# A change to a kernel

A Trainium2 kernel in raw Bass. Each change is traced through the code before it is run; then its result is given, and at the end why.

## The inputs

From the reference program:

~~~python
D_MODEL = 1024
BATCH = 1
SEQ = 512
DEPTH = 1
ATTN_HEAD_DIM = 64
ATTN_WIDTH = D_MODEL // 2
ATTN_HEADS = ATTN_WIDTH // ATTN_HEAD_DIM
GLA_HEADS = 4
GLA_VAL_WIDTH = D_MODEL // 2
GLA_KEY_WIDTH = GLA_VAL_WIDTH // 2
GLA_DK = GLA_KEY_WIDTH // GLA_HEADS
GLA_DV = GLA_VAL_WIDTH // GLA_HEADS
GLA_GATE_RANK = 16
GLA_TAU = 16.0
GLA_CHUNK = 64
MIX_WIDTH = ATTN_WIDTH + GLA_VAL_WIDTH
IN_SPLITS = (ATTN_WIDTH, ATTN_WIDTH, ATTN_WIDTH,
             GLA_KEY_WIDTH, GLA_KEY_WIDTH, GLA_VAL_WIDTH, GLA_VAL_WIDTH, 2 * GLA_GATE_RANK)
IN_WIDTH = sum(IN_SPLITS)
DILATED_BRANCHES = ((128, 1), (512, 4), (2048, 16))
HALF_SPAN = 64
T5_BUCKETS = 32
T5_MAX_DISTANCE = 1024
NEG_INF = -1e30
N_EXPERTS = 32
TOP_K = 4
D_FF = D_MODEL
SWIGLU_LIMIT = 7.0
SWIGLU_ALPHA = 1.702
MOE_BLOCK = 128
NORM_EPS = 1e-5
kernel_name = "hybrid_dilated_attn_gla_moe_encoder"
_drawn_inputs = setup_inputs
def setup_inputs(seed: int = 0) -> dict:
    key = jax.random.key(seed)
    ks = jax.random.split(key, 20)
    f32 = jnp.float32
    nrm = lambda k, shape, s: jax.random.normal(k, shape, f32) * s
    return {
        "x": nrm(ks[0], (BATCH, SEQ, D_MODEL), 1.0),
        "norm1_g": 1.0 + nrm(ks[1], (DEPTH, D_MODEL), 0.02),
        "w_in": nrm(ks[2], (DEPTH, D_MODEL, IN_WIDTH), D_MODEL ** -0.5),
        "rel_bias": nrm(ks[3], (T5_BUCKETS, ATTN_HEADS), 0.5),
        "gla_wg_fwd": nrm(ks[4], (DEPTH, GLA_GATE_RANK, GLA_KEY_WIDTH), GLA_GATE_RANK ** -0.5),
        "gla_bg_fwd": nrm(ks[5], (DEPTH, GLA_KEY_WIDTH), 0.1),
        "gla_wg_bwd": nrm(ks[6], (DEPTH, GLA_GATE_RANK, GLA_KEY_WIDTH), GLA_GATE_RANK ** -0.5),
        "gla_bg_bwd": nrm(ks[7], (DEPTH, GLA_KEY_WIDTH), 0.1),
        "gla_norm_g": 1.0 + nrm(ks[8], (DEPTH, GLA_VAL_WIDTH), 0.02),
        "w_out": nrm(ks[9], (DEPTH, MIX_WIDTH, D_MODEL), MIX_WIDTH ** -0.5),
        "norm2_g": 1.0 + nrm(ks[10], (DEPTH, D_MODEL), 0.02),
        "router_w": nrm(ks[11], (DEPTH, D_MODEL, N_EXPERTS), D_MODEL ** -0.5),
        "router_b": nrm(ks[12], (DEPTH, N_EXPERTS), 0.01),
        "moe_w1": nrm(ks[13], (DEPTH, N_EXPERTS, D_MODEL, 2 * D_FF), D_MODEL ** -0.5),
        "moe_b1": nrm(ks[14], (DEPTH, N_EXPERTS, 2 * D_FF), 0.01),
        "moe_w2": nrm(ks[15], (DEPTH, N_EXPERTS, D_FF, D_MODEL), D_FF ** -0.5),
        "moe_b2": nrm(ks[16], (DEPTH, N_EXPERTS, D_MODEL), 0.01),
        "final_g": 1.0 + nrm(ks[17], (D_MODEL,), 0.02),
    }
def setup_inputs(seed=0):
    import zlib
    import numpy as np
    out = dict(_drawn_inputs(seed))
    spreads = {}
    factors = {'moe_b1': 8.0, 'moe_b2': 8.0, 'final_g': 2.874}
    for name, (base, spread) in spreads.items():
        noise = np.random.default_rng([zlib.crc32(name.encode()), seed]).standard_normal(out[name].shape)
        drawn = base * np.exp(spread * noise) if base else spread * noise
        out[name] = __import__('jax').numpy.asarray(drawn.astype(out[name].dtype))
    for name, factor in factors.items():
        out[name] = (out[name] * factor).astype(out[name].dtype)
    return out
~~~

## The kernel

This version passes the check below. Parts that the changes do not touch are left out, as marked.

~~~python
from contextlib import ExitStack
import numpy as np
import concourse.bass as bass
from concourse import mybir
F32 = mybir.dt.float32
I32 = mybir.dt.int32
U32 = mybir.dt.uint32
ALU = mybir.AluOpType
ACT = mybir.ActivationFunctionType
AX = mybir.AxisListType
P = 128
D, SEQ = 1024, 512
NT, NK = SEQ // P, D // P
# ... lines 14 to 22 left out
E, TOPK, FF = 32, 4, 1024
NF = FF // P
LIMIT, ALPHA = 7.0, 1.702
SLOTS = 96
GR = 32
NG = SLOTS // GR
NJ = P // GR
THR = (SEQ - 1) // SLOTS
MAXO = SEQ * TOPK // (SLOTS + 1)
# ... lines 32 to 37 left out
TW = SEQ + 3 * P
CI, CU, CO, CIO = 0, 128, 256, 384
CTH = CIO + E
CTK = CTH + THR
CJ = CTK + NT
CSN = CJ + 1
NCF = CSN + SLOTS
V1, V2, VB, VG, NV = 0, 8, 16, 20, 24
def ranks_of_slots():
    i = np.arange(SLOTS)
    return GR * (i // GR) + 8 * (i % 4) + i % GR // 4
def shape_constants():
# ... lines 50 to 55 left out
    cf[:, CTH:CTK] = SLOTS * np.arange(1, THR + 1)
    cf[:, CTK:CJ] = NJ * (P * np.arange(NT)[None, :] + p[:, None] - PAD)
# ... lines 58 to 80 left out
def pre_jobs():
# ... lines 82 to 101 left out
    for t in range(NT):
        jobs += [(("at", t, par), "v") for par in range(2)] + [(("go", t), "v")]
# ... lines 104 to 113 left out
    for t in range(NT):
        if t:
            late += [(("xT", t - 1, 0), "a"), (("xT", t - 1, 1), "v"), (("lgp", t - 1), "a"), (("lg", t - 1), "v")]
# ... lines 117 to 119 left out
        if t == NT - 1:
            late += [(("xT", t, 0), "a")]
        late += [(("wo", t, 1), "v")]
    late += [(("xT", NT - 1, 1), "v"), (("lg", NT - 1), "v"), (("rank", NT - 1), "v")]
# ... lines 124 to 127 left out
    jobs += [(("tab",), "v", 7), (("rep",), "v", order[(ring + 3) % 7])]
    return jobs
def encoder_block(nc, x, norm1_g, norm2_g, bg_f, bg_b, gla_g, w_in, rel_bias, wg_f, wg_b, w_out, router_w, router_b,
                  w1, b1, w2, b2, final_g, const_f, const_late, const_i, const_rel, out):
    ctx = ExitStack()
    def sem(name):
        return ctx.enter_context(nc.semaphore(name))
    SIZE = 53208
    RING = 40960
    mem = ctx.enter_context(nc.sbuf_tensor("mem", [P, SIZE], F32))
    def view(at, *shape, parts=P, dt=F32):
        n = int(np.prod(shape))
        assert at + n <= SIZE
        a = mem[0:parts, at:at + n]
        if dt is not F32:
            a = a.bitcast(dt)
        if len(shape) == 2:
            a = a.rearrange("p (a b) -> p a b", a=shape[0])
        if len(shape) == 3:
            a = a.rearrange("p (a b c) -> p a b c", a=shape[0], b=shape[1])
        if len(shape) == 4:
            a = a.rearrange("p (a b c d) -> p a b c d", a=shape[0], b=shape[1], c=shape[2])
        return a
    W1 = [view(16384 * q, NK, 2 * FF) for q in range(2)]
    W2 = view(32768, NF, D)
    wA, wB, wC, wD = 0, 4096, 8192, 12288
    o_nt, o_qk, o_qd, o_kd, o_ks, o_gqk = 16384, 20480, 24576, 26624, 28672, 30720
# ... lines 155 to 158 left out
    XN = view(o_qk, NT, D)
    QK = view(o_qk, NK, SEQ)
    OS = [QK[:, s, :] for s in (0, 1, 2, 4)]
    QD, KD, KS = view(o_qd, 4, 512), view(o_kd, 4, 512), view(o_ks, 4, 512)
    RELF, OH = view(o_kd, REL, parts=HA), view(o_kd + REL, REL, parts=33)
    VRW, RX = view(o_ks, P, parts=NV), view(o_ks + P, HA, parts=33)
    GQ, GK = view(o_gqk, 2, SEQ), view(o_gqk + 1024, 2, SEQ)
    KN = view(o_gqk, 4, NT, P)
    GO = view(o_gqk, NT, 512)
    MIX = view(o_ks, 2, NT, NK // 2, P)
    gA, gB = view(o_ga, 4, 512), view(o_gb, 4, 512)
    ST = view(o_ga, 4, NCH, DV)
    GV = view(o_gv, NT, 512)
    gT_, AB = view(o_gt, 4, 512), view(o_gt, 4, 512)
    WARM = view(o_gt, 512)
    AB_PARTS = AB.rearrange("p q (f d c) -> p q f d c", f=2, d=2)
# ... lines 175 to 197 stand in the diff
    HB = view(o_l, NG, 2 * FF // NJ)
    SGM = view(o_l + 1536, NG, FF // NJ)
    ACTV = view(o_l + 2304, NG, FF // NJ)
    YB = view(o_l + 2304, NG, D // NJ)
    ATT = view(o_l + 3072, NG, NF, GR)
    o_t = RING + 4096
    TB = view(o_t, 4, TW)
# ... lines 205 to 211 stand in the diff
    OH0 = [view(at + 2 * COLS * (t % NG) + 2 * E + SLOTS * (t // NG), SLOTS) for t in range(NT)]
    SEL = [view(at + 2 * COLS * g + 2 * E + 2 * SLOTS, P) for g in range(NG)]
    TAB = view(at, NG, COLS, 2)
    TABI = view(take(2 * NG * COLS), NG, COLS, 2, dt=I32)
    T96 = view(take(2 * E), 2 * E, parts=SLOTS)
    CMP = view(take(E * THR), E, THR)
    NB, BE = view(take(E), E), view(take(E), E)
    PAIR = view(take(HALF), HALF, parts=GR)
    BLK = view(take(2), 2, parts=GR)
    PN, PN2, PNE, PNL, FULL, FULL2, FIRST, SHIFT = (view(take(1), 1, parts=GR) for _ in range(8))
    REST, OF, OM, OU, UNKNOWN, USED = (view(take(2), 2, parts=GR) for _ in range(6))
    YN = view(o_t + 2048, NG, D // NJ)
    z = o_t + 2048
# ... lines 225 to 228 left out
    assert z + 544 <= o_t + 3072
    assert at <= o_t + 4 * TW + 2048, at
    at = o_t + 4 * TW + 2048
    o_av = o_t + 4 * TW
# ... lines 233 to 238 left out
    G2Q = view(o_zt, D // NJ)
    B1Q, B1T = view(o_wg, 2 * FF // NJ), view(o_zt, 2 * FF // NJ)
    B2Q, B2T = view(o_gz, D // NJ), view(o_t + 1536, D // NJ)
    CF = view(take(NCF), NCF)
# ... lines 243 to 249 left out
    mx4, den4, rden = (view(take(16), 4, NT) for _ in range(3))
    MX = view(take(NT * 8), NT, 8)
    IX = view(take(NT * 8), NT, 8, dt=U32)
    IXF = view(take(NT * TOPK), NT, TOPK)
    GT = view(take(NT * TOPK), NT, TOPK)
    g4 = view(take(NT), NT)
    RA = view(take(NT * TOPK), NT * TOPK)
    CJI = view(take(1), 1, dt=I32)
    RB = view(take(E), E)
    held = view(take(3 + NG + NT), 3 + NG + NT)
# ... lines 260 to 265 stand in the diff
    PAY, PAYI = view(o_pay, NT, TOPK, 2), view(o_pay, NT, TOPK, 2, dt=I32)
    DST = view(take(NT * TOPK), NT * TOPK, dt=I32)
    OVC = view(take(TOPK * THR), TOPK, THR)
    OV, SA, NO = (view(take(TOPK), TOPK) for _ in range(3))
    EMAP = view(take(64), 64, parts=1, dt=I32)
    CMAP = view(take(64), 64, parts=1, dt=I32)
    PAIRS = view(take(3), 3, parts=1, dt=I32)
    assert at <= o_ci + 2 * P, at
    XF = view(0, NT, D)
    FG = view(4096, D)
    JUNKF = view(5120, D)
    OHL, ROW = view(6144, NG, SEQ), view(6144 + NG * SEQ, SEQ)
    ident = CF[:, CI:CI + P]
    ones = CF[:, CO:CO + P]
    above = CF[:, CU:CU + P]
    thr = CF[:, CTH:CTH + THR].unsqueeze(1)
    banks = ctx.enter_context(nc.psum_tensor("banks", [P, 8 * 512], F32))
    bank = [banks[:, 512 * i:512 * (i + 1)] for i in range(8)]
    WIDE = banks[:, 1024:3072].rearrange("p (j n) -> p j n", j=NJ)[:, :, 0:D // NJ]
    rel_d = nc.dram_tensor("rel_d", [HA, REL], F32)
    hn_d = nc.dram_tensor("hn_d", [SEQ, D], F32)
    sum_d = nc.dram_tensor("sum_d", [SEQ * NJ, D // NJ], F32)
    tab_d = nc.dram_tensor("tab_d", [SLOTS * OV_COLS, 2], I32)
    jobs = pre_jobs()
    index = {name: j for j, (name, _, _) in enumerate(jobs)}
    emptied, before = [], []
    count, last = {"v": 0, "a": 0}, {}
    for j, (_, e, b) in enumerate(jobs):
# ... lines 294 to 299 left out
    def bank_of(name):
        return bank[jobs[index[name]][2]]
    def wait_empty(eng, *names):
        most = {}
        for n in names:
            j = index[n]
            most[jobs[j][1]] = max(most.get(jobs[j][1], 0), emptied[j])
        for e, v in most.items():
            eng.wait_ge(bank_empty[e], v)
    def wait_full(eng, name):
        eng.wait_ge(bank_full, index[name] + 1)
    s_ident, s_const, s_vec, s_oh, s_rel, s_wg = (sem(n) for n in (
# ... lines 312 to 318 stand in the diff
    ch_v, ch_a = sem("vector_chain"), sem("scalar_chain")
    s_var, s_sq, s_sd = sem("variance_ready"), sem("squares_summed"), sem("root_taken")
    s_xn = sem("x_normalized")
    s_ln, s_b, s_gd, s_ex, s_k = (sem(n) for n in (
        "gate_log_ready", "decay_sum_ready", "decay_rest_ready", "decay_exp_ready", "decayed_ready"))
    s_sig0 = sem("out_gate_sigmoid")
    s_zero = sem("score_buffer_zero")
    s_abs = sem("chunk_scores_added")
    s_os = sem("gla_out_ready")
    s_neg, s_p, s_rd, s_pn = (sem(n) for n in (
# ... lines 329 to 331 left out
    s_hx, s_hn, s_hst = sem("x_by_norm2_ready"), sem("h_ready"), [sem(f"h{t}_stored") for t in range(NT)]
    s_dt, s_exg, s_exr = sem("choices_ready"), sem("top_logits_ready"), sem("top_exp_ready")
    s_rhs, s_tabm = sem("table_operands_ready"), sem("table_tile_added")
# ... lines 335 to 337 left out
    s_w1 = [[sem(f"w1_{'ab'[q]}{k}_loaded") for k in range(NK // 2)] for q in range(2)]
# ... lines 339 to 341 left out
    s_xt = sem("xt_ready")
# ... lines 343 to 362 left out
    def _(sp):
        def load_x(t):
            sp.dma_start(X[:, t, :], x[t * P:(t + 1) * P, :]).then_inc(s_x[t], 16)
# ... lines 366 to 377 left out
        sp.dma_start(CF[:, P:NCF], const_f[:, P:NCF]).then_inc(s_const, 16)
        sp.dma_start(CIt, const_i).then_inc(s_const, 16)
        load_win("ak", OFF_AK)
        load_win("gv", OFF_GV)
        wait_full(sp, ("gqk", 3))
        load_win("av", OFF_AV)
        wait_full(sp, ("aq", 3))
        load_win("go", OFF_GO)
        wait_full(sp, ("o", NT - 1, 1))
        wout = w_out.rearrange("(k p) n -> p k n", p=P)
        for f in range(2):
# ... lines 389 to 405 stand in the diff
            sp.dma_start(G2Q[GR * j:GR * (j + 1), :], bass.AP(norm2_g.tensor, j * (D // NJ), [[0, GR], [1, D // NJ]])).then_inc(s_g2q, 16)
        for g in range(NG):
            sp.dma_start(SEL[g], const_late[:, g * P:(g + 1) * P]).then_inc(s_sel, 16)
        sp.wait_ge(s_tz, 16)
        sp.dma_start(B1Q[::GR, :], b1[0, :].rearrange("(j n) -> j n", j=NJ)).then_inc(s_b1, 16)
        sp.dma_start(B2Q[::GR, :], b2[0, :].rearrange("(j n) -> j n", j=NJ)).then_inc(s_b2, 16)
        rows = sum_d.ap().rearrange("(t p j) n -> t p (j n)", p=P, j=NJ)
        for t in range(NT):
            wait_full(sp, ("wo", t, 1))
            quarter = slice(512 * t, 512 * (t + 1))
            sp.dma_start(W1[1][:, NK - 2:NK, quarter],
                         w1[1].rearrange("(p k) n -> p k n", k=NK)[:, NK - 2:NK, quarter]).then_inc(s_w1[1][NK // 2 - 1], 16)
            if t == NT - 1:
                static_w2(0, 0)
            sp.wait_ge(s_hn, t + 1)
            sp.dma_start(hn_d[t * P:(t + 1) * P, :], HN[t % 2]).then_inc(s_hst[t], 16)
            sp.dma_start(rows[t], X[:, t, :]).then_inc(s_acc0, 16)
# ... lines 423 to 429 stand in the diff
            sp.dma_start(W1[q][:, 2 * k:2 * k + 2, :],
                         w1[bass.ds(e, 1), :, :].rearrange("e (p k) n -> (e p) k n", k=NK)[:, 2 * k:2 * k + 2, :]
                         ).then_inc(s_w1[q][k], 16)
        def load_w2(f, e):
            sp.dma_start(W2[:, 4 * f:4 * f + 4, :],
                         w2[bass.ds(e, 1), :, :].rearrange("e (p f) n -> (e p) f n", f=NF)[:, 4 * f:4 * f + 4, :]
                         ).then_inc(s_w2[f], 16)
        def reload(i, q, place):
            e1 = sp.value_load(EMAP[0:1, bass.ds(2 * i + (q + 1), 1)], min_val=0, max_val=E - 1)
            e2 = sp.value_load(EMAP[0:1, bass.ds(2 * i + (q + 2), 1)], min_val=0, max_val=E - 1)
# ... lines 440 to 457 left out
        sp.dma_start(ROW, bass.AP(const_rel.tensor, 33 * REL, [[0, P], [1, SEQ]])).then_inc(s_row, 16)
        sp.dma_start(FG, bass.AP(final_g.tensor, 0, [[0, P], [1, D]])).then_inc(s_fg, 16)
        e1 = sp.value_load(EMAP[0:1, bass.ds(2 * pairs + 1, 1)], min_val=0, max_val=E - 1)
# ... lines 461 to 471 left out
    def _(pe):
        done = [0]
        def begin(name):
# ... lines 475 to 477 left out
            return bank_of(name)
# ... lines 479 to 483 left out
        for _ in range(5):
# ... lines 485 to 619 left out
        def chunk_scores(t):
            if t == 0:
                pe.wait_ge(s_k, 12)
            to = [begin(("at", t, par)) for par in range(2)]
# ... lines 624 to 632 left out
            for par in range(2):
                full(("at", t, par), m[par])
# ... lines 635 to 670 left out
            for k in ks:
                m = pe.matmul(b[:, :], MIX[:, k // 4, t, k % 4, :], WO[:, k, n * 512:(n + 1) * 512],
                              start=k == 0, stop=k == NK - 1)
            return m
        def turned_x(t, q):
            wait_empty(pe, ("wo", t, q))
            b = begin(("xT", t, q))
            for c in range(4):
                k = 4 * q + c
                m = pe.transpose(b[:, c * P:(c + 1) * P], X[:, t, k * P:(k + 1) * P], ident)
# ... lines 681 to 693 stand in the diff
            b = begin(("rank", t))
            if t:
                pe.matmul(b[:, 0:E], ones, MSUM[t - 2] if t > 1 else MSEL[:, 0, :], start=True, stop=False)
            full(("rank", t), pe.matmul(b[:, 0:E], above, MSEL[:, t, :], start=t == 0, stop=True))
        def first_tokens(t, r):
            if t == 0 and r != 1:
                begin(("x0", r // 2))
            pe.wait_ge(s_oh0, t + 1)
            for j in range(NJ):
                m = pe.matmul(bank_of(("x0", r // 2))[GR * j:GR * (j + 1), (r % 2) * 256:(r % 2) * 256 + 256],
                              OH0[t][:, GR * r:GR * (r + 1)], X[:, t, 256 * j:256 * (j + 1)],
                              start=t == 0 and r != 1, stop=t == NT - 1, skip_group_check=True)
            return m
        tab = bank_of(("tab",))
        def table(t):
            if t == 0:
# ... lines 710 to 716 stand in the diff
        wait_empty(pe, ("pv", 0), ("pv", 1))
        wide = [begin(("wo", 0, n)) for n in range(2)]
        mixed(wide[0], 0, 0, range(0, 2))
        values(3)
        wait_empty(pe, ("pv", 2))
        mixed(wide[0], 0, 0, range(2, 3))
        for h in range(HG):
            b = begin(("gT", h))
            for t in range(NT):
                if h == 0:
# ... lines 727 to 736 left out
        for t in range(1, NT):
            b = begin(("wo", t, 0))
            if t:
# ... lines 740 to 743 left out
                wait_empty(pe, ("xT", t - 1, 0), ("xT", t - 1, 1))
# ... lines 745 to 749 left out
                full(("lg", t - 1), pe.matmul(begin(("lg", t - 1))[:, 0:E], LGT, STACK, start=True, stop=True))
# ... lines 751 to 753 left out
            if t:
# ... lines 755 to 762 left out
                table(t - 1).then_inc(s_tabm, 1)
# ... lines 764 to 767 left out
        wait_empty(pe, ("xT", u, 0))
# ... lines 769 to 772 left out
        wait_empty(pe, ("xT", u, 1))
# ... lines 774 to 785 left out
        full(("total",), pe.matmul(b[:, 0:E], ones, MSEL[:, u, :], start=False, stop=True))
        def spread():
            b = begin(("rep",))
            wait_empty(pe, ("tab",))
            pe.wait_ge(s_sel, 16 * NG)
            for g in range(NG):
                m = pe.matmul(b[:, g * 2 * E:(g + 1) * 2 * E], SEL[g][0:SLOTS, :], T96, start=True, stop=True)
            full(("rep",), m)
        def hidden(q, r, k):
            for j in range(NJ):
                m = pe.matmul(bank[r][GR * j:GR * (j + 1), :], XT[:, r, k, :],
                              W1[q][:, k, 512 * j:512 * (j + 1)], start=k == 0, stop=k == NK - 1)
# ... lines 798 to 808 left out
        def first_parts():
            pe.wait_ge(s_w1[0][0], 16)
            for r in range(NG):
# ... lines 812 to 814 left out
                if r == 1:
                    full(("tab",), table(u))
            m.then_inc(s_used, 1)
            pe.wait_ge(s_w1[0][1], 16)
            for k in range(2, 4):
                for r in range(NG):
                    m = hidden(0, r, k)
                if k == 2:
                    spread()
            m.then_inc(s_used, 1)
            assert done[0] == len(jobs)
        def expert(i, q, groups, begun=0):
            if not begun:
# ... lines 828 to 834 stand in the diff
                    m.then_inc(s_used, 1)
            pe.wait_ge(s_w1[q][NK // 2 - 1], 16 * i + (16 + 16 * (NT - 1) * q))
            for r in range(groups):
                for k in range(NK - LATE, NK):
                    m = hidden(q, r, k)
                    if r == groups - 1 and k % 2 and (groups == NG or k < NK - 1):
                        m.then_inc(s_used, 1)
                if r < NG - 1:
                    m.then_inc(s_hf, 1)
            if groups < NG:
# ... lines 845 to 873 left out
        for j in range(NJ):
            if j:
                pe.wait_ge(s_yb, 2 * NG * pairs + (NG + j))
            pe.matmul(bank[LAST[0][j]][:, 0:D // NJ], ident, XF[:, 0, j * (D // NJ):(j + 1) * (D // NJ)],
                      start=True, stop=False, skip_group_check=True)
        pe.wait_ge(s_ohl, NG - 1)
        for t in range(NT):
# ... lines 881 to 884 left out
            for r in range(NG - 1):
                if t == 0:
                    pe.wait_ge(s_yn, 2 * NG * pairs + (NG + r + 1))
                for j in range(NJ):
                    m = pe.matmul(bank[LAST[t][j]][:, 0:D // NJ], OHL[GR * j:GR * (j + 1), r, t * P:(t + 1) * P],
# ... lines 890 to 893 left out
    def _(pool):
# ... lines 895 to 907 left out
        pool.memset(MSK[:, 0, bass.ds(0, NCH, CH)], 0.0).then_inc(s_ms, 1)
        pool.memset(MSK[:, 1, bass.ds(CH - 1, NCH, CH)], 0.0).then_inc(s_ms, 1)
# ... lines 910 to 917 left out
        pool.dma_start(tab_d.ap().rearrange("(s c) v -> s (c v)", s=SLOTS), B1Q[0:SLOTS, 0:2 * OV_COLS].bitcast(I32)).then_inc(s_tz, 16)
        pool.wait_ge(s_tz, 16)
        def directions_added(t):
            wait_empty(pool, ("at", t, 0), ("at", t, 1))
# ... lines 922 to 930 left out
        last_entry = pool.to_reg(SLOTS * OV_COLS - 1)
        quarters = hn_d.ap().rearrange("t (j n) -> (t j) n", j=NJ)
        def rows_of(dst, column):
            return pool.tensor_tensor(dst, TABI[:, :, column, 0:1].rearrange("p a b c -> p (a b c)"),
                                      CJI.to_broadcast([P, NG]), ALU.add)
        def gather(column, copied):
# ... lines 937 to 939 left out
            for r in range(NG):
                pool.indirect_dma_start(out=XG[:, r, :], out_offset=None, in_=quarters,
                                        in_offset=bass.IndirectOffsetOnAxis(GI[:, r:r + 1], 0),
                                        bounds_check=last_row, oob_is_err=False).then_inc(s_gath, 16)
        def normed(t):
            for n in range(2):
                half = slice(n * 512, (n + 1) * 512)
                wait_empty(pool, ("wo", t, n))
                pool.tensor_tensor(HN[t % 2][:, half], X[:, t, half], G2[:, half], ALU.mult).then_inc(s_hx, 1)
        def overflow(t):
            pool.wait_ge(s_pay, t + 1)
            hold(NG + 1 + t)
            for a in range(TOPK):
# ... lines 953 to 959 stand in the diff
        pool.wait_ge(s_hst[0], 16)
        normed(2)
        overflow(1)
        pool.wait_ge(s_hst[1], 16)
        normed(3)
        overflow(2)
        pool.memset(TABI[:, :, COLS - 1, :], 0).then_inc(s_idx, 1)
        pool.wait_ge(s_hst[2], 16)
        pool.wait_ge(s_hst[3], 16)
# ... lines 969 to 972 left out
        pool.wait_ge(s_ov, 16 * NT * TOPK)
# ... lines 974 to 981 left out
        with pool.Fori(0, 2 * pairs + 1) as g:
            column = pool.value_load(CMAP[0:1, bass.ds(g, 1)], min_val=0, max_val=COLS - 1)
            pool.tensor_copy(GTC, TAB[:, :, bass.ds(column, 1), 1:2].rearrange("p a b c -> p (a b c)")).then_inc(s_gc, 1)
            rows_of(SI, bass.ds(column, 1)).then_inc(s_si, 1)
            column = pool.value_load(CMAP[0:1, bass.ds(g + 2, 1)], min_val=0, max_val=COLS - 1)
            pool.wait_ge(s_xt, NG * g + 2 * NG)
            gather(bass.ds(column, 1), g + 3)
            pool.wait_ge(s_si, g + 1)
            for r in range(NG):
                pool.wait_ge(s_yn, NG * g + r + 1)
                hold(r)
                pool.indirect_dma_start(out=sum_d.ap(), out_offset=bass.IndirectOffsetOnAxis(SI[:, r:r + 1], 0),
# ... lines 994 to 996 left out
        column = pool.value_load(CMAP[0:1, bass.ds(2 * pairs + 1, 1)], min_val=0, max_val=COLS - 1)
        pool.tensor_copy(GTC, TAB[:, :, bass.ds(column, 1), 1:2].rearrange("p a b c -> p (a b c)")).then_inc(s_gc, 1)
        pool.tensor_copy(VL, TABI[:, :, bass.ds(column, 1), 0:1].rearrange("p a b c -> p (a b c)")).then_inc(s_vl, 1)
# ... lines 1000 to 1004 left out
    def _(act):
        def emptied_by(ins):
            ins.then_inc(bank_empty["a"], 1)
        def plain(name, dst, scale=1.0):
            wait_full(act, name)
            emptied_by(act.activation(dst, bank_of(name)[:, :], ACT.Copy, scale=scale))
        def by_tiles(name, k, scale=1.0):
            wait_full(act, name)
            emptied_by(act.activation(MIX[:, k // 4, :, k % 4, :], bank_of(name)[:, :].rearrange("p (t b) -> p t b", t=NT), ACT.Copy,
                                      scale=scale))
        def mean_root(t, done):
            act.wait_ge(s_sq, done)
            act.activation(st4[:, t:t + 1], st4[:, t:t + 1], ACT.Sqrt, bias=EPSt, scale=1.0 / D).then_inc(s_sd, 1)
# ... lines 1018 to 1021 left out
        for src, at_row in ((norm1_g, V1), (norm2_g, V2), (bg_f, VB), (bg_b, VB + 2), (gla_g, VG)):
# ... lines 1023 to 1025 left out
        def squared_x(t):
            act.wait_ge(s_x[t], 16)
            act.activation(JUNK, X[:, t, :], ACT.Square, accum_out=st4[:, t:t + 1]).then_inc(s_sq, 1)
            mean_root(t, t + 1)
        def turned_n(t):
            wait_empty(act, ("vec",))
            wait_full(act, ("nT", t, 1))
            for c in range(4):
                k = 4 + c
                ins = act.activation(NTt[:, k, t * P:(t + 1) * P], bank_of(("nT", t, 1))[:, c * P:(c + 1) * P], ACT.Copy,
                                     scale=VT[:, V1 + k:V1 + k + 1])
            emptied_by(ins)
# ... lines 1038 to 1041 left out
        emptied_by(act.activation(RELF[:, 512:1024], bank_of(("rel", 1))[0:HA, :], ACT.Copy))
        wait_empty(act, ("rel", 0), ("rel", 1))
        act.dma_start(rel_d.ap(), RELF).then_inc(s_relst, 16)
# ... lines 1045 to 1052 left out
        def bias_rows(h):
            act.dma_start(TB[:, h % 4, :], bass.AP(rel_d, h * REL, [[1, P], [1, TW]])).then_inc(s_tb[h % 4], 16)
        act.wait_ge(s_sq, NT)
        act.wait_ge(s_relst, 16)
# ... lines 1057 to 1068 left out
        def decays(i):
# ... lines 1070 to 1075 left out
            act.activation(EG[:, i, :], gB[:, i, bass.ds(first, NCH, CH)], ACT.Exp, scale=1.0 / TAU).then_inc(s_ex, 1)
# ... lines 1077 to 1097 left out
        for i in range(4):
            wait_full(act, ("kst", i))
            emptied_by(act.activation(KN[:, i, :, :], bank_of(("kst", i))[:, :].rearrange("p (a b) -> p a b", b=P), ACT.Copy))
# ... lines 1101 to 1118 left out
        for t in range(NT):
            wait_full(act, ("go", t))
            act.activation(GO[:, t, :], bank_of(("go", t))[:, :], ACT.Sigmoid).then_inc(s_sig0, 1)
# ... lines 1122 to 1124 left out
            for par in range(2):
                wait_full(act, ("o", t, par))
                emptied_by(act.activation(OS[t].rearrange("p (f q e) -> p q f e", f=2, q=2)[:, par, :, :],
                                          bank_of(("o", t, par))[:, 0:256].rearrange("p (f e) -> p f e", f=2), ACT.Copy))
# ... lines 1129 to 1131 left out
        root(1, st16)
        by_tiles(("pv", 2), 2)
        turned(7, (0, 2))
        by_tiles(("pv", 3), 3)
        for h in range(HG):
            by_tiles(("gT", h), 4 + h, VT[:, VG + h:VG + h + 1])
        def squares(t, n):
            wait_empty(act, ("wo", t, n))
            act.wait_ge(s_sq, NT + 2 * t + n)
            act.activation(JUNK2, X[:, t, n * 512:(n + 1) * 512], ACT.Square,
# ... lines 1142 to 1148 stand in the diff
            act.activation(GT[:, t, :], GT[:, t, :], ACT.Exp, accum_out=g4[:, t:t + 1]).then_inc(s_exr, 1)
        for t in range(NT):
            if t:
                turned_x(t - 1)
                wait_full(act, ("lgp", t - 1))
                emptied_by(act.activation(LGT, bank_of(("lgp", t - 1))[:, 0:P], ACT.Copy))
            squares(t, 0)
            if t:
                top_exp(t - 1)
            if t == NT - 1:
# ... lines 1159 to 1162 left out
            act.wait_ge(s_hx, 2 * t + 2)
# ... lines 1164 to 1171 left out
        with act.Fori(0, 2 * pairs + 2) as g:
            following = act.value_load(EMAP[0:1, bass.ds(g + 1, 1)], min_val=0, max_val=E - 1)
            act.wait_ge(s_b1p, g + 1)
            act.dma_start(B1Q[::GR, :], b1[bass.ds(following, 1), :].rearrange("e (j n) -> (e j) n", j=NJ)).then_inc(s_b1, 16)
            act.wait_ge(s_b2p, g + 1)
            act.dma_start(B2Q[::GR, :], b2[bass.ds(following, 1), :].rearrange("e (j n) -> (e j) n", j=NJ)).then_inc(s_b2, 16)
# ... lines 1178 to 1193 left out
    def _(v):
        chain = [0]
        def link(ins):
            chain[0] += 1
            ins.then_inc(ch_v, 1)
            v.wait_ge(ch_v, chain[0])
        def emptied_by(ins):
            ins.then_inc(bank_empty["v"], 1)
        def chunks(a):
            return a.rearrange("p (n c) -> p n c", c=CH)
        def bcast(a, n):
            return a.unsqueeze(len(a.shape)).to_broadcast([*a.shape, n])
        def normalized(t):
            v.wait_ge(s_sd, t + 1)
            link(v.reciprocal(st4[:, t:t + 1], st4[:, t:t + 1]))
            v.tensor_scalar(XN[:, t, :], X[:, t, :], st4[:, t:t + 1], None, ALU.mult).then_inc(s_xn, 1)
        def turned_n(t, q):
            wait_full(v, ("nT", t, q))
            emptied_by(v.tensor_tensor(NTt[:, 4 * q:4 * q + 4, t * P:(t + 1) * P],
                                       bank_of(("nT", t, q))[:, :].rearrange("p (a b) -> p a b", b=P),
                                       bcast(VT[:, V1 + 4 * q:V1 + 4 * q + 4], P), ALU.mult))
# ... lines 1215 to 1217 left out
        emptied_by(v.tensor_copy(VT, bank_of(("vec",))[:, 0:NV]))
# ... lines 1219 to 1223 left out
        emptied_by(v.tensor_copy(RELF[:, 0:512], bank_of(("rel", 0))[0:HA, :]))
# ... lines 1225 to 1229 left out
        emptied_by(v.tensor_copy(ZT, bank_of(("gz",))[:, :]))
        for i in range(4):
            wait_full(v, ("gate", i))
            emptied_by(v.tensor_scalar(gA[:, i, :], bank_of(("gate", i))[:, :], VT[:, VB + i:VB + i + 1], None, ALU.add))
        def decay_sums(i):
            v.wait_ge(s_ln, i + 1)
            link(v.scalar_tensor_tensor(gA[:, i, :], gA[:, i, :], 0.0, gT_[:, i, :], ALU.min, ALU.subtract))
# ... lines 1237 to 1240 left out
            v.tensor_tensor(chunks(KS[:, i, :]), bcast(gB[:, i, bass.ds(first, NCH, CH)], CH), chunks(gB[:, i, :]),
# ... lines 1242 to 1257 left out
        def logits(i, t):
            for h in (2 * i, 2 * i + 1):
# ... lines 1260 to 1262 left out
                emptied_by(v.tensor_tensor_reduce(
                    out=LP[h][:, t, :], in0=bank_of(("s", h, t))[:, :],
# ... lines 1265 to 1276 left out
        def states(i):
# ... lines 1278 to 1282 left out
            for q, n in enumerate(order):
                add = bank_of(("ds", i, n % 2))[:, (n // 2) * DV:(n // 2 + 1) * DV]
# ... lines 1285 to 1287 left out
                else:
                    ins = v.scalar_tensor_tensor(ST[:, i, to, :], ST[:, i, n, :], EG[:, i, n:n + 1], add,
                                                 ALU.mult, ALU.add)
                if q < NCH - 3:
                    link(ins)
                else:
                    emptied_by(ins)
                    wait_empty(v, ("ds", i, n % 2))
        def turned(h, *kbs):
            for kb in kbs:
                wait_full(v, ("pt", h, kb))
                emptied_by(v.tensor_copy(PT[h][:, kb, :], bank_of(("pt", h, kb))[:, :]))
# ... lines 1300 to 1327 left out
        def masked(t):
            for par in range(2):
                wait_full(v, ("at", t, par))
                if t >= 2:
                    v.wait_ge(s_abs, t - 1)
                for fc in range(2):
                    ins = v.copy_predicated(
                        AB[:, 2 * (t % 2) + par, fc * 256:(fc + 1) * 256].rearrange("p (d c) -> p d c", d=2), mask,
                        bank_of(("at", t, par))[:, fc * 256:(fc + 1) * 256].rearrange("p (d c) -> p d c", d=2))
                    if fc == 0:
                        link(ins)
                emptied_by(ins)
        def gla_squares(t):
            wait_empty(v, ("o", t, 1))
            link(v.tensor_tensor(SQT, OS[t], OS[t], ALU.mult))
            link(v.tensor_reduce(st16[:, t, :], SQT.rearrange("p (h e) -> p h e", h=HG), AX.X, ALU.add))
        v.wait_ge(s_zero, 1)
        v.wait_ge(s_const, 32)
        for t in range(NT):
# ... lines 1347 to 1350 left out
            emptied_by(v.tensor_tensor(GO[:, t, :], GO[:, t, :], bank_of(("go", t))[:, :], ALU.mult))
# ... lines 1352 to 1354 left out
        def gated(t):
            o3 = OS[t].rearrange("p (h e) -> p h e", h=HG)
            link(v.tensor_tensor(o3, o3, bcast(st16[:, t, :], DV), ALU.mult))
            v.tensor_tensor(OS[t], OS[t], GO[:, t, :], ALU.mult).then_inc(s_os, 1)
        normalize(3, NT - 1)
        turned(4, 1, 3)
        gla_squares(NT - 1)
        v.tensor_scalar(st16, st16, 1.0 / DV, EPS, ALU.mult, ALU.add).then_inc(s_var, 1)
        turned(5, 1, 3)
        wait_empty(v, ("go", NT - 1))
        turned(6, 1, 3)
        v.wait_ge(s_sd, NT + 1)
        link(v.reciprocal(st16, st16))
        gated(0)
        gated(1)
# ... lines 1370 to 1376 stand in the diff
        after_slots = CF[:, CSN:CSN + SLOTS].unsqueeze(1).to_broadcast([P, TOPK, SLOTS])
        v.tensor_copy(EMAP[:, 0:4], CF[0:1, CIO:CIO + 4]).then_inc(ch_v, 1)
        v.tensor_copy(CMAP[:, 0:4], CF[0:1, CIO:CIO + 4]).then_inc(ch_v, 1)
        v.tensor_copy(CJI, CF[:, CJ:CJ + 1]).then_inc(ch_v, 1)
        chain[0] += 3
        def added(t, n):
            wait_full(v, ("wo", t, n))
            emptied_by(v.tensor_tensor(X[:, t, n * 512:(n + 1) * 512], bank_of(("wo", t, n))[:, :],
                                       X[:, t, n * 512:(n + 1) * 512], ALU.add))
        def variance(t):
            v.wait_ge(s_sq, NT + 2 * t + 2)
            v.tensor_scalar(st4[:, t:t + 1], ssq[:, t, 0:1], ssq[:, t, 1:2], 1.0 / D, ALU.add, ALU.mult).then_inc(s_var, 1)
        def inverse(t):
            v.wait_ge(s_sd, NT + 2 + t)
# ... lines 1391 to 1397 stand in the diff
            emptied_by(v.scalar_tensor_tensor(LG, bank_of(("lg", t))[:, 0:E], st4[:, t:t + 1], RB,
                                              ALU.mult, ALU.add))
            wait_empty(v, ("lg", t))
# ... lines 1401 to 1430 stand in the diff
            rank = RA[:, TOPK * t:TOPK * (t + 1)]
            v.tensor_copy(PAYI[:, t, :, 0], CF[:, CTK + t:CTK + t + 1].to_broadcast([P, TOPK])).then_inc(ch_v, 1)
            v.tensor_copy(PAY[:, t, :, 1], GT[:, t, :]).then_inc(ch_v, 1)
            chain[0] += 2
            link(v.tensor_tensor(OVC, bcast(rank, THR), thr.to_broadcast([P, TOPK, THR]), ALU.is_ge))
            link(v.tensor_reduce(OV, OVC, AX.X, ALU.add))
            link(v.scalar_tensor_tensor(SA, rank, float(OV_COLS), IXF[:, t, :], ALU.mult, ALU.add))
            link(v.scalar_tensor_tensor(SA, OV, float(E - SLOTS * OV_COLS), SA, ALU.mult, ALU.add))
            link(v.tensor_scalar(NO, OV, 0.0, 1.0e6, ALU.is_equal, ALU.mult))
            v.scalar_tensor_tensor(DST[:, TOPK * t:TOPK * (t + 1)], SA, -float(E), NO, ALU.add, ALU.add).then_inc(s_pay, 1)
# ... lines 1441 to 1453 left out
                inverse(t)
        u = NT - 1
        turned_x(u)
        inverse(u)
        top4(u)
        first_slots(u)
        slotted(u)
        def token_turned(r):
            v.transpose(XT[:, r, :, :], XG[:, r, :].rearrange("p (i k) -> p k i", k=NK)).then_inc(s_xt, 1)
        def tokens_turned():
# ... lines 1464 to 1469 stand in the diff
        wait_empty(v, ("x0", 0))
        token_turned(0)
        token_turned(1)
        wait_full(v, ("x0", 1))
        emptied_by(v.tensor_tensor(XG[:, 2, :], bank_of(("x0", 1))[:, 0:D // NJ], G2Q, ALU.mult))
        wait_empty(v, ("x0", 1))
        token_turned(2)
        weighted(u)
        v.wait_ge(s_hst[NT - 2], 16)
        wait_full(v, ("total",))
        v.tensor_scalar(MANY, bank_of(("total",))[0:GR, 4:E], float(2 * GR), None, ALU.is_gt).then_inc(ch_v, 1)
        chain[0] += 1
        emptied_by(v.tensor_tensor(CMP, bcast(bank_of(("total",))[:, 0:E], THR), thr.to_broadcast([P, E, THR]), ALU.is_gt))
# ... lines 1483 to 1487 left out
        def wide(a, n):
            return a.unsqueeze(1).to_broadcast([GR, 2, n])
# ... lines 1490 to 1492 left out
        linked(v.tensor_reduce(NB, CMP, AX.X, ALU.add),
# ... lines 1494 to 1497 left out
        linked(v.tensor_scalar(PAIR, CF[0:GR, CIO:CIO + HALF], 2.0, BE[0:GR, E - 1:E], ALU.mult, ALU.is_lt))
        linked(v.tensor_reduce(PN, PAIR, AX.X, ALU.add))
        v.tensor_scalar(PAIRS[:, N_FULL:N_FULL + 1], FULL[0:1, :], PN[0:1, 0:1], 2.0, ALU.add, ALU.add).then_inc(s_emap, 1)
        wait_full(v, ("tab",))
        emptied_by(v.tensor_copy(T96, bank_of(("tab",))[0:SLOTS, 0:2 * E]))
        linked(v.tensor_scalar(BLK[:, 0:1], CF[0:GR, CTK:CTK + 1], 1.0 / NJ, float(PAD - 4), ALU.mult, ALU.add),
               v.tensor_scalar(BLK[:, 1:2], CF[0:GR, CTK:CTK + 1], 1.0 / NJ, float(PAD - 4 + GR), ALU.mult, ALU.add),
               v.tensor_scalar(PNE, PN, float(E // 2 - 1), None, ALU.add),
               v.tensor_scalar(PNL, PN, float(E // 2 - 3), None, ALU.add),
               v.scalar_tensor_tensor(FEW, CF[0:GR, CIO:CIO + n_rest], some, NTH, ALU.add, ALU.subtract))
# ... lines 1508 to 1512 left out
        rows = bank_of(("rep",))[:, 0:NG * 2 * E].rearrange("p (g e v) -> p g e v", g=NG, v=2)
        v.tensor_copy(TABI[:, :, 0:E, 0], rows[:, :, :, 0]).then_inc(s_tabr, 1)
        emptied_by(v.tensor_copy(TAB[:, :, 0:E, 1], rows[:, :, :, 1]))
        overflowing(u)
        linked(v.tensor_scalar(FULL2, FULL, 2.0, None, ALU.mult),
# ... lines 1518 to 1520 left out
               v.tensor_tensor(OVE, wide(BE[0:GR, :], E), BLK.unsqueeze(2).to_broadcast([GR, 2, E]), ALU.is_le))
        linked(v.tensor_tensor(DIF, DIF, MANY, ALU.mult),
               v.tensor_reduce(OF, OVE, AX.X, ALU.add))
# ... lines 1524 to 1526 left out
        linked(v.tensor_scalar(REST, BLK, PN2, None, ALU.subtract),
# ... lines 1528 to 1530 left out
               v.tensor_reduce(OM, OVE, AX.X, ALU.add))
# ... lines 1532 to 1536 left out
        linked(v.tensor_tensor(WHO, wide(ORD, n_rest), REST.unsqueeze(2).to_broadcast([GR, 2, n_rest]), ALU.is_equal),
               v.scalar_tensor_tensor(OM, OM, float(E), OU, ALU.add, ALU.add),
               v.tensor_tensor(OF, OF, USED, ALU.mult))
        linked(v.tensor_tensor(WHO, WHO, wide(CF[0:GR, CIO + 4:CIO + E], n_rest), ALU.mult),
               v.tensor_scalar(OM, OM, float(COLS - 1), float(1 - COLS), ALU.min, ALU.add))
        linked(v.tensor_reduce(REST, WHO, AX.X, ALU.add), v.tensor_tensor(OM, OM, USED, ALU.mult))
# ... lines 1543 to 1615 left out
        def total(t):
            v.wait_ge(s_yl[t], 16)
            v.wait_ge(s_add, t + 1)
            if t == NT - 1:
                whole = XF[:, t, :].rearrange("p (j n) -> p j n", j=NJ)
                ins = v.tensor_tensor(whole, whole, WIDE, ALU.add)
            else:
                for j in range(NJ):
                    part = XF[:, t, j * (D // NJ):(j + 1) * (D // NJ)]
                    ins = v.tensor_tensor(part, part, bank[LAST[t][j]][:, 0:D // NJ], ALU.add)
# ... lines 1626 to 1634 left out
def kernel(**inputs):
# ... lines 1636 to 1639 left out
    arrays = {
        "x": a["x"].reshape(SEQ, D), "norm1_g": a["norm1_g"].reshape(NK, P), "norm2_g": a["norm2_g"].reshape(NK, P),
        "bg_f": a["gla_bg_fwd"].reshape(2, P), "bg_b": a["gla_bg_bwd"].reshape(2, P),
        "gla_g": a["gla_norm_g"].reshape(4, P), "w_in": a["w_in"].reshape(D, IN_W), "rel_bias": a["rel_bias"],
        "wg_f": a["gla_wg_fwd"].reshape(RANK, 256), "wg_b": a["gla_wg_bwd"].reshape(RANK, 256),
        "w_out": a["w_out"].reshape(D, D), "router_w": a["router_w"].reshape(D, E),
        "router_b": a["router_b"].reshape(1, E), "w1": a["moe_w1"].reshape(E, D, 2 * FF),
        "b1": a["moe_b1"].reshape(E, 2 * FF), "w2": a["moe_w2"].reshape(E, FF, D), "b2": a["moe_b2"].reshape(E, D),
        "final_g": a["final_g"].reshape(1, D), "const_f": cf, "const_late": cl, "const_i": ci, "const_rel": oh,
# ... lines 1649 to 1652 left out
    args.append(nc.dram_tensor("out_y", (SEQ, D), F32, kind="ExternalOutput").ap())
    encoder_block(nc, *args)
    r = run_bass_kernel_spmd(nc, [{f"in_{n}": v for n, v in arrays.items()}], core_ids=[0])
    return r.results[0]["out_y"].reshape(1, SEQ, D)
~~~

## The check

Each version is built for the chip and then run in the instruction-level simulator with its race detector on. The run must end, and the outputs must be finite and agree with the reference within bounds. A version can fail by a data race, a semaphore race, a deadlock, NaN or inf, wrong values, a read of memory that it has not written, or a refusal by the build. The simulator fills memory that was never written with NaN and refuses most reads of bytes that still belong to an earlier tile.

## Change 1, to the kernel above

~~~diff
--- before.py
+++ after.py
@@ -175,23 +175,21 @@
     WO = view(32768, NK, D)
     LP = [view((wC, wD, wA, wC)[h // 2] + 2048 * (h % 2), NT, SEQ) for h in range(HA)]
     PT = [view((wA, wC, wD, wA)[h // 2] + 2048 * (h % 2), NT, SEQ) for h in range(HA)]
-    at = o_qd
+    at = o_kd
     def take(n):
         nonlocal at
         at += n
         return at - n
     RWs = view(take(NK * E), NK, E)
-    G2 = view(take(D), D)
-    RHS = [view(take(2 * TOPK * E), TOPK, E, 2) for _ in range(2)]
-    ONS = [view(take(TOPK * SLOTS), TOPK, SLOTS) for _ in range(2)]
-    OHT = [view(take(TOPK * E), TOPK, E) for _ in range(2)]
+    RHS = view(take(2 * TOPK * E), TOPK, E, 2)
+    ONS = view(take(TOPK * SLOTS), TOPK, SLOTS)
+    OHT = view(take(TOPK * E), TOPK, E)
     LG = view(take(E), E)
     OHV = view(take(TOPK * E), TOPK, E)
     MSEL = view(take(NT * E), NT, E)
     MSUM = [view(take(E), E) for _ in range(2)]
     JUNK2 = view(take(512), 512)
-    FST, RK = view(take(TOPK), TOPK), view(take(1), 1)
-    STACK, LGT = view(take(E), E), view(take(P), P)
+    STACK = view(take(E), E)
     assert at <= o_ks, at
     X = view(RING, NT, D)
     o_l = RING
@@ -205,7 +203,7 @@
     JUNK = view(o_t, D)
     ABS = [view(o_t + 512 * q, 2, 2, P) for q in range(2)]
     HN = [view(o_t + 2048 + D * q, D) for q in range(2)]
-    HT = [view(o_t + NK * P * q, NK, P) for q in range(2)]
+    HT, G2 = view(o_t, NK, P), view(o_t + NK * P, D)
     XG = view(o_t, NG, D // NJ)
     XT = view(o_t + 768, NG, NK, GR)
     at = o_t + 4096
@@ -260,6 +258,7 @@
     GI, SI = (view(take(NG), NG, dt=I32) for _ in range(2))
     GTC, VL = view(take(NG), NG), view(take(NG), NG)
     EPSt, DUM = view(take(1), 1), view(take(4), 4)
+    LGT, FST, RK = view(take(P), P), view(take(TOPK), TOPK), view(take(1), 1)
     assert at <= SIZE, at
     at = o_ci
     o_pay = take(NT * TOPK * 2)
@@ -312,7 +311,7 @@
         "ident_loaded", "const_loaded", "vec_loaded", "onehot_loaded", "relbias_loaded", "gatew_loaded"))
     s_x = [sem(f"x{t}_loaded") for t in range(NT)]
     s_win = {k: sem(f"win_{k}_loaded") for k in ("gqk", "gz", "gv", "go", "aq", "ak", "av")}
-    s_relst, s_rw = sem("rel_stored"), sem("router_loaded")
+    s_relst, s_rw, s_g2 = sem("rel_stored"), sem("router_loaded"), sem("norm2_loaded")
     s_wo = [sem(f"wout_half{f}_loaded") for f in range(2)]
     s_tb = [sem(f"toeplitz{i}_loaded") for i in range(4)]
     s_ms, s_warm, s_gqk2 = sem("pool_memset"), sem("warm_operand_zero"), sem("win_gqk_second_half_loaded")
@@ -389,17 +388,20 @@
             sp.dma_start(WO[:, 4 * f:4 * f + 4, :], wout[:, 4 * f:4 * f + 4, :]).then_inc(s_wo[f], 16)
         sp.dma_start(RWs, router_w.rearrange("(k p) e -> p k e", p=P)).then_inc(s_rw, 16)
         sp.dma_start(RB, bass.AP(router_b.tensor, 0, [[0, P], [1, E]])).then_inc(s_rw, 16)
-        sp.dma_start(G2, bass.AP(norm2_g.tensor, 0, [[0, P], [1, D]])).then_inc(s_rw, 16)
         def static_w1(q, k, e):
             sp.dma_start(W1[q][:, 2 * k:2 * k + 2, :],
                          w1[e].rearrange("(p k) n -> p k n", k=NK)[:, 2 * k:2 * k + 2, :]).then_inc(s_w1[q][k], 16)
+        def static_row(k):
+            sp.dma_start(W1[1][:, k, :], w1[1].rearrange("(p k) n -> p k n", k=NK)[:, k, :]).then_inc(s_w1[1][k // 2], 16)
         def static_w2(f, e):
             sp.dma_start(W2[:, 4 * f:4 * f + 4, :],
                          w2[e].rearrange("(p f) n -> p f n", f=NF)[:, 4 * f:4 * f + 4, :]).then_inc(s_w2[f], 16)
         wait_full(sp, ("pv", NP - 1))
+        sp.dma_start(G2, bass.AP(norm2_g.tensor, 0, [[0, P], [1, D]])).then_inc(s_g2, 16)
         for k in range(NK // 2):
             static_w1(0, k, 0)
         static_w1(1, 0, 1)
+        static_row(NK - 4)
         wait_full(sp, ("gT", HG - 1))
         static_w1(1, 1, 1)
         for j in range(NJ):
@@ -423,7 +425,7 @@
         static_w2(1, 0)
         wait_full(sp, ("x0", 1))
         wait_full(sp, ("tab",))
-        static_w1(1, 2, 1)
+        static_row(NK - 3)
         sp.wait_ge(s_emap, 3)
         pairs = loaded(sp, N_PAIRS)
         def load_w1(q, k, e):
@@ -681,13 +683,13 @@
             full(("xT", t, q), m)
         def logits(b, t, ks):
             for k in ks:
-                m = pe.matmul(b[:, 0:E], HT[t % 2][:, k, :], RWs[:, k, :], start=k == 0, stop=k == NK - 1)
+                m = pe.matmul(b[:, 0:E], HT[:, k, :], RWs[:, k, :], start=k == 0, stop=k == NK - 1)
             return m
         def logit_parts(t):
             b = begin(("lgp", t))
             for k in range(NK):
                 j = k % NJ
-                m = pe.matmul(b[GR * j:GR * (j + 1), 0:P], RWs[:, k, :], HT[t % 2][:, k, :], start=k < NJ, stop=k >= NJ)
+                m = pe.matmul(b[GR * j:GR * (j + 1), 0:P], RWs[:, k, :], HT[:, k, :], start=k < NJ, stop=k >= NJ)
             full(("lgp", t), m)
         def ranks(t):
             pe.wait_ge(s_dt, t + 1)
@@ -710,7 +712,7 @@
                 begin(("tab",))
             pe.wait_ge(s_rhs, t + 1)
             for a in range(TOPK):
-                m = pe.matmul(tab[0:SLOTS, 0:2 * E], ONS[t % 2][:, a, :], RHS[t % 2][:, a, :, :],
+                m = pe.matmul(tab[0:SLOTS, 0:2 * E], ONS[:, a, :], RHS[:, a, :, :],
                               start=t == 0 and a == 0, stop=t == NT - 1 and a == TOPK - 1)
             return m
         pe.wait_ge(s_wo[0], 16)
@@ -828,7 +830,7 @@
                 pe.wait_ge(s_xt, 2 * NG * i + (NG * q + NG))
             for k in range(begun, NK - LATE):
                 if k % 2 == 0:
-                    pe.wait_ge(s_w1[q][k // 2], 16 * i + 16)
+                    pe.wait_ge(s_w1[q][k // 2], 16 * i + (32 if q == 1 and k == NK - 4 else 16))
                 for r in range(groups):
                     m = hidden(q, r, k)
                 if k % 2:
@@ -953,7 +955,7 @@
                 pool.indirect_dma_start(out=tab_d.ap(), out_offset=bass.IndirectOffsetOnAxis(DST[:, TOPK * t + a:TOPK * t + a + 1], 0),
                                         in_=PAYI[:, t, a, :], in_offset=None, bounds_check=last_entry,
                                         oob_is_err=False).then_inc(s_ov, 16)
-        pool.wait_ge(s_rw, 48)
+        pool.wait_ge(s_g2, 16)
         normed(0)
         normed(1)
         overflow(0)
@@ -1142,7 +1144,7 @@
                            accum_out=ssq[:, t, n:n + 1]).then_inc(s_sq, 1)
         def turned_x(t):
             wait_full(act, ("xT", t, 0))
-            emptied_by(act.activation(HT[t % 2][:, 0:4, :], bank_of(("xT", t, 0))[:, :].rearrange("p (a b) -> p a b", b=P),
+            emptied_by(act.activation(HT[:, 0:4, :], bank_of(("xT", t, 0))[:, :].rearrange("p (a b) -> p a b", b=P),
                                       ACT.Copy))
         def top_exp(t):
             act.wait_ge(s_exg, t + 1)
@@ -1370,7 +1372,7 @@
         turned(7, 1, 3)
         gated(2)
         gated(3)
-        v.wait_ge(s_rw, 48)
+        v.wait_ge(s_rw, 32)
         v.tensor_tensor(RWs, RWs, bcast(VT[:, V2:V2 + NK], E), ALU.mult).then_inc(s_rwg, 1)
         v.tensor_reduce(STACK, ident.rearrange("p (j e) -> p e j", j=NJ), AX.X, ALU.add).then_inc(s_rwg, 1)
         io = CF[:, CIO:CIO + E]
@@ -1391,7 +1393,7 @@
             v.reciprocal(st4[:, t:t + 1], st4[:, t:t + 1]).then_inc(s_rs, 1)
         def turned_x(t):
             wait_full(v, ("xT", t, 1))
-            emptied_by(v.tensor_copy(HT[t % 2][:, 4:8, :], bank_of(("xT", t, 1))[:, :].rearrange("p (a b) -> p a b", b=P)))
+            emptied_by(v.tensor_copy(HT[:, 4:8, :], bank_of(("xT", t, 1))[:, :].rearrange("p (a b) -> p a b", b=P)))
         def top4(t):
             wait_full(v, ("lg", t))
             v.wait_ge(s_rs, t + 1)
@@ -1401,30 +1403,30 @@
             link(v.max(MX[:, t, :], LG))
             link(v.max_index(IX[:, t, :], MX[:, t, :], LG))
             link(v.tensor_copy(IXF[:, t, :], IX[:, t, 0:TOPK]))
-            link(v.tensor_tensor(OHT[t % 2], bcast(IXF[:, t, :], E), io.unsqueeze(1).to_broadcast([P, TOPK, E]),
+            link(v.tensor_tensor(OHT, bcast(IXF[:, t, :], E), io.unsqueeze(1).to_broadcast([P, TOPK, E]),
                                  ALU.is_equal))
-            v.tensor_reduce(MSEL[:, t, :], OHT[t % 2].rearrange("p k e -> p e k"), AX.X, ALU.add).then_inc(s_dt, 1)
+            v.tensor_reduce(MSEL[:, t, :], OHT.rearrange("p k e -> p e k"), AX.X, ALU.add).then_inc(s_dt, 1)
             v.tensor_scalar(GT[:, t, :], MX[:, t, 0:TOPK], MX[:, t, 0:1], None, ALU.subtract).then_inc(s_exg, 1)
-            if t >= 2:
-                v.wait_ge(s_tabm, t - 1)
-            v.tensor_scalar(RHS[t % 2][:, :, :, 0], OHT[t % 2], CF[:, CTK + t:CTK + t + 1], None, ALU.mult)
+            if t:
+                v.wait_ge(s_tabm, t)
+            v.tensor_scalar(RHS[:, :, :, 0], OHT, CF[:, CTK + t:CTK + t + 1], None, ALU.mult)
         def first_slots(t):
             wait_full(v, ("rank", t))
             link(v.scalar_tensor_tensor(RK, bank_of(("rank", t))[:, 0:1], 1.0, MSEL[:, t, 0:1], ALU.add, ALU.mult))
             v.tensor_scalar(OH0[t], CF[:, CSN:CSN + SLOTS], RK, st4[:, t:t + 1],
                             ALU.is_equal, ALU.mult).then_inc(s_oh0, 1)
         def slotted(t):
-            emptied_by(v.tensor_tensor(OHV, OHT[t % 2],
+            emptied_by(v.tensor_tensor(OHV, OHT,
                                        bank_of(("rank", t))[:, 0:E].unsqueeze(1).to_broadcast([P, TOPK, E]), ALU.mult))
             wait_empty(v, ("rank", t))
             link(v.tensor_reduce(RA[:, TOPK * t:TOPK * (t + 1)], OHV, AX.X, ALU.add))
-            link(v.scalar_tensor_tensor(ONS[t % 2], bcast(RA[:, TOPK * t:TOPK * (t + 1)], SLOTS), 1.0, after_slots,
+            link(v.scalar_tensor_tensor(ONS, bcast(RA[:, TOPK * t:TOPK * (t + 1)], SLOTS), 1.0, after_slots,
                                         ALU.add, ALU.is_equal))
         def weighted(t):
             v.wait_ge(s_exr, t + 1)
             link(v.reciprocal(g4[:, t:t + 1], g4[:, t:t + 1]))
             link(v.tensor_scalar(GT[:, t, :], GT[:, t, :], g4[:, t:t + 1], None, ALU.mult))
-            v.tensor_tensor(RHS[t % 2][:, :, :, 1], OHT[t % 2], bcast(GT[:, t, :], E), ALU.mult).then_inc(s_rhs, 1)
+            v.tensor_tensor(RHS[:, :, :, 1], OHT, bcast(GT[:, t, :], E), ALU.mult).then_inc(s_rhs, 1)
         def overflowing(t):
             if 0 < t < NT - 1:
                 link(v.tensor_tensor(MSUM[t - 1], MSUM[0] if t > 1 else MSEL[:, 0, :], MSEL[:, t, :], ALU.add))
@@ -1464,6 +1466,7 @@
             for r in range(NG):
                 token_turned(r)
         v.wait_ge(s_g2q, 16 * NJ)
+        v.wait_ge(s_hx, 2 * NT)
         wait_full(v, ("x0", 0))
         emptied_by(v.tensor_tensor(XG[:, 0:2, :], bank_of(("x0", 0))[:, :].rearrange("p (r n) -> p r n", r=2),
                                    G2Q.unsqueeze(1).to_broadcast([P, 2, D // NJ]), ALU.mult))
~~~

### Trace

1. The hunks, in order.
   - Layout: the router scratch starts at `o_kd` instead of `o_qd`. RHS, ONS and OHT become single. G2 leaves, as do LGT, FST and RK.
   - `HT` becomes single at `o_t`, with G2 at `o_t + 1024`.
   - LGT, FST and RK go to the tail before `assert at <= SIZE`.
   - New semaphore `s_g2`.
   - SP: the G2 load moves after `("pv", NP - 1)`. `static_row` loads W1[1] row 4 early and row 5 late.
   - PE: HT, ONS and RHS lose their index. The expert wait becomes 32 for q=1, k=4.
   - Pool waits `s_g2` 16.
   - ACT and V: single HT; `s_rw` 32.
   - V: `top4` waits `s_tabm` t when t > 0; a new wait `s_hx` 2*NT precedes XG.

2. Scratch space at `o_kd` = 26624, limit `o_ks` = 28672, so 2048 words. RWs 256, RHS 256, ONS 384, OHT 128, LG 32, OHV 128, MSEL 128, MSUM 64, JUNK2 512, STACK 32 sum to 1920 words, 7680 of 8192 bytes. The assertion holds.

3. The tail grows by 128+4+1 = 133 words under SIZE 53208. Takes at lines 243 to 249 and the start offsets at 233 to 238 are left out, so the total cannot be formed. This stays as a small unproven risk, as does the one more semaphore.

4. Does the scratch now hit live KD or RELF? The first writer is the RWs DMA, issued after SP's `wait_full(sp, ("o", NT - 1, 1))`. PE issues the chunk scores that use KD before the `o` banks, and the Trainium skill's TensorE page states that MATMULs complete in program order. RELF went to rel_d before `s_relst`, far earlier. Nothing printed reads either later.

5. W1[1] row k sits at 16384 + 2048k. Row 4 is 24576..26624, exactly the QD block; row 5 is 26624..28672, exactly the scratch block. Row 4 is loaded after `("pv", NP - 1)`, itself after `("o", 3, 1)`. QD's last readers are the GLA products, already complete, and the old scratch no longer lies there. OS rows 0, 1, 2 and 4 of QK end at 23040, below row 4. Closed.

6. Row 5 is loaded after `x0` 1 and `tab` are full. The last `table(u)` reads ONS and RHS before `full(("tab",), ...)`; the `total` matmul reading MSEL precedes it on PE; OHT's last read is in `weighted(u)`, whose increment of `s_rhs` `table(u)` needs. All scratch use is over.

7. Count on `s_w1[1][2]`: row 4 adds 16, row 5 adds 16, giving 32; each reload through `load_w1` adds 16. The wait is 16i+32: i=0 needs 32, i=1 needs 48, the last i=pairs needs 16*pairs+32. Could one row plus a reload reach 32? Both rows need their full 16 before expert 1 can use them, and a reload follows that use. `s_w1[1][3]` keeps its own 64-based count. For q=0 the constant remains 16. Any other wait on this semaphore in lines 845 to 873 is not shown.

8. G2 occupies 46080..47104, inside TB (45056..48640, rows 1 and 2). Can a head's bias rows still be read? TB's readers are V's `tensor_tensor_reduce` instructions for LP. The DMA waits for the last `pv`, whose operand PT[7] needs `turned(7, 1, 3)` on V, after all logits on that in-order engine, and bank_empty takes the order to PE. JUNK and ABS end at 46080. G2 has a writer before its first read: Pool waits `s_g2` 16, the only increment. `s_rw` now totals 32 from RWs and RB, and V waits 32.

9. HT single: can ACT overwrite HT for t while PE reads t-1? The job list puts `lgp` t-1 before `xT` t: for t=1, `lgp` 0 belongs to iteration 1 and `xT` 1 to iteration 2. For t=3, `xT` (3,0) comes late in iteration 3, after `lgp` 2. ACT and V both wait for the xT bank to be full, a count past the older `lgp`. XG and XT overlay HT only after `x0` 0 is full, which follows `lg` 3 on PE because `first_slots(u)` follows `top4(u)`. WAR is ordered for every trip.

10. RHS and ONS single. `top4(t)` waits `s_tabm` >= t before writing RHS column 0; PE raises it once after `table(0)`, `table(1)` and `table(2)`. t=1 needs 1, t=3 needs 3, and three increments exist. ONS is written in `slotted(t)`, after this wait. Could the wait block forever? `table(t-1)` stands in PE iteration t; `lg` t comes in iteration t+1, or after the loop for t=3. `top4(t)` already waits for `lg` t, so the table is already issued, and the earlier code needed `weighted(t-1)` to come before that too. No cycle.

11. OHT single: `top4(t)` writes it before the `s_tabm` wait. Its readers are V's own `slotted(t-1)` and `weighted(t-1)`. The full `lg` t follows `table(t-1)`, which needed `s_rhs` t from `weighted(t-1)`, so those reads have finished. Its own readers come after a `link`.

12. XT is 45824..46592 and B2T 46592..46848; both overlap G2. `v.wait_ge(s_hx, 2 * NT)` asks 8; `normed` gives 2 per t, four calls, 8. It precedes the XG and XT writes. B2T's writer is not printed, and no printed line between `slotted(u)` and that wait writes it.

13. Does the new wait lock V against Pool? `normed(3)` needs `s_hst[1]`, `overflow(1)` and emptied `wo` banks. `overflow(1)` needs `s_pay` 2: `rank` 3 uses MSUM[1] made in `overflowing(2)`, so V has passed `overflowing(1)` before `first_slots(u)`. `s_hst[1]` needs SP's store after `s_hn` 2, made from `normed(1)` and the roots of tile 1. SP's other waits there are on `wo` banks, already produced. None of these waits for XG, so 8 arrives.

14. LGT, FST and RK keep one copy with new addresses; their shapes and partition counts are unchanged. New operands stay unit-step SBUF views of the same dtype, and `static_row` is a plain [P, 2048] copy.

15. The riskiest new access is XT over G2, closed by `v.wait_ge(s_hx, 2 * NT)`; next is RHS reuse, closed by `v.wait_ge(s_tabm, t)`. What remains is the unprintable tail sum and unseen waits. The forecast is a pass.

Verdict before the run: it passes the check (chance of passing: 85 in 100).

### Result

The version passed the check. It also gave the right result on a Trainium2 chip.

## Why change 1 passed

A near version failed with a data race:

~~~text
RaceCondition: Single-core race (core 0)
WRITE(mem) without proper synchronization with prior op READ(mem) which is Pool instruction #48, but this WRITE is only synchronized with Pool instructions through #42.
Prior Instruction I-3156 :  PL TensorTensor wait:S[bank_empty_v]>=91 out=[dt.float32@mem_set+48128:[[53208, 128], [1, 512]]] in=[dt.float32@mem_set+44032:[[53208, 128], [1, 512]], dt.float32@mem_set+46080:[[53208, 128], [1, 512]]] op=AluOpType.mult  update:S[x_by_norm2_ready]++1
Current Instruction I-4446 : DVE StreamTranspose out=[dt.float32@mem_set+46080:[[53208, 128], [1, 256]]] in=[dt.float32@mem_set+45312:[[53208, 128], [1, 8], [8, 32]]]  update:S[xt_ready]++1
~~~

From that version to this one:

~~~diff
--- before.py
+++ after.py
@@ -1467,4 +1467,5 @@
                 token_turned(r)
         v.wait_ge(s_g2q, 16 * NJ)
+        v.wait_ge(s_hx, 2 * NT)
         wait_full(v, ("x0", 0))
         emptied_by(v.tensor_tensor(XG[:, 0:2, :], bank_of(("x0", 0))[:, :].rearrange("p (r n) -> p r n", r=2),
~~~

The weakest place is G2's new home. `HT, G2 = view(o_t, NK, P), view(o_t + NK * P, D)` puts G2 at 46080 to 47104. `XT = view(o_t + 768, NG, NK, GR)` occupies 45824 to 46592, so they share 46080 to 46592. Before the change G2 stood in the `o_qd` scratch, away from XT.

Pool reads G2 in `normed(t)`, while the Vector engine reaches XT through `x0`, which depends on PE and not on `normed(3)`. Only `v.wait_ge(s_hx, 2 * NT)` makes the Vector engine wait for `normed(3)`: four `normed` calls add 2 each, so 8 means every G2 read has completed.

The near version lacks that line, and its message names the pair. I-3156 reads X at 44032 (tile 3, first half) and G2 at 46080 and writes HN[1] at 48128: it is `normed(3)`, n = 0. I-4446 transposes XG row 1 from 45312 into XT row 1 at 46080: it is `token_turned(1)`. `token_turned(0)` ends at 46080 and misses G2. The write was synchronized with Pool only through #42, and the read is #48.

The rule, that a write must be ordered after an earlier read on another engine, comes from the message; the overview page of the Trainium skill also calls unsynchronized access to the same memory a real hazard.

The trace in hindsight. The forecast was right. Step 12 decided it: XT over G2, closed by the count of 8. Step 15 ranked this access first, and the near version's message confirms it.

Step 11 is false in "Its readers are V's own `slotted(t-1)` and `weighted(t-1)`": `top4(t-1)` also reads OHT twice, for MSEL and for RHS column 0. The closure survives, since both reads are earlier on the same engine than `weighted(t-1)`, whose increment is awaited. Step 14 is false in "New operands stay unit-step": `RHS[:, :, :, 0]` and `RHS[:, :, :, 1]` step by 2 words and `OHT.rearrange("p k e -> p e k")` steps by 32, though these steps are the same as before the change.

The pass settles for this build the tail space of step 3, the unseen waits of step 7 and the cycle doubts of steps 10 and 13. Steps 3, 4, 7, 12 (B2T's writer) and 13 rested partly on left-out lines.

To carry over. When a buffer moves into memory that a later buffer reuses, list every engine that still reads it and check that the first overlapping write waits for the last of those reads, with the increments counted.
